# A change to a kernel

A Trainium2 kernel in raw Bass. Each change is traced through the code before it is run; then its result is given, and at the end why.

## The inputs

From the reference program:

~~~python
D_MODEL = 2048
BATCH = 1
SEQ = 128
DEPTH = 1
DEC_BATCH = 1
DEC_SEQ = 256
PAST_LEN = 128
GRID_W = 64
N_HEADS = 16
N_KV_HEADS = 4
HEAD_DIM = D_MODEL // N_HEADS
Q_WIDTH = N_HEADS * HEAD_DIM
KV_WIDTH = N_KV_HEADS * HEAD_DIM
HY_WIDTH = D_MODEL // 2
HY_SHORT_K = 3
HY_EMB_DIM = 33
HY_FILTER_HIDDEN = 64
HY_FAST_DECAY = 0.3
HY_SLOW_DECAY = 1.5
HY_DECAY_TARGET = 1e-2
N_BRANCH = 2
IN_WIDTH = Q_WIDTH + 2 * KV_WIDTH + 3 * HY_WIDTH + N_BRANCH * D_MODEL
N_EXPERTS = 16
EXPERT_FF = D_MODEL // 2
CAPACITY_FACTOR = 2
Q_BLOCK = 128
ROPE_THETA = 10000.0
NORM_EPS = 1e-6
kernel_name = 'hybrid_diffusion_attn_hyena_ec_step'
~~~

The reference program's inputs, by name, type and shape:

~~~text
x_prompt: float32 [1, 128, 2048]
x_sample: float32 [1, 256, 2048]
cache_k_ctx: float32 [1, 1, 128, 4, 128]
cache_v_ctx: float32 [1, 1, 128, 4, 128]
c: float32 [1, 2048]
c_ctx: float32 [2048]
w_ada: float32 [1, 2048, 12288]
b_ada: float32 [1, 12288]
g_pre_mix: float32 [1, 2048]
g_post_mix: float32 [1, 2048]
g_pre_ffn: float32 [1, 2048]
g_post_ffn: float32 [1, 2048]
w_in: float32 [1, 2048, 10240]
q_norm_g: float32 [1, 128]
k_norm_g: float32 [1, 128]
w_attn_o: float32 [1, 2048, 2048]
hy_conv_w: float32 [1, 3, 3072]
hy_conv_b: float32 [1, 3072]
hy_f1_w: float32 [1, 33, 64]
hy_f1_b: float32 [1, 64]
hy_sin_freq: float32 [1, 64]
hy_f2_w: float32 [1, 64, 64]
hy_f2_b: float32 [1, 64]
hy_f3_w: float32 [1, 64, 2048]
hy_skip: float32 [1, 1024]
w_hy_o: float32 [1, 1024, 2048]
w_out: float32 [1, 2048, 2048]
w_router: float32 [1, 2048, 16]
w_exp_gate: float32 [1, 16, 2048, 1024]
w_exp_up: float32 [1, 16, 2048, 1024]
w_exp_down: float32 [1, 16, 1024, 2048]
~~~

## The kernel

This version passes the check below. Parts that the changes do not touch are left out, as marked.

~~~python
from contextlib import ExitStack
import math
import numpy as np
import concourse.bass as bass
from concourse import mybir
F32 = mybir.dt.float32
ALU = mybir.AluOpType
ACT = mybir.ActivationFunctionType
AX_X = mybir.AxisListType.X
ds = bass.ds
P = 128
D = 2048
KT = D // P
NC_ = 512
HK = 8
TC, TL = 128, 256
# ... lines 17 to 24 left out
HYT = HYW // P
HYH = HYT // 2
# ... lines 27 to 46 left out
SHIFT1, SCALE1, GATE1, SHIFT2, SCALE2, GATE2 = range(6)
C_COND, C_BADA, C_GPRE1, C_GPOST1, C_GPRE2, C_GPOST2, C_CW, C_CB, C_SKIP = 0, 32, 128, 144, 160, 176, 192, 264, 288
N_COLS = 296
# ... lines 50 to 53 left out
def build(nc, x_prompt, x_sample, cache_k, cache_v, cols, w_ada, w_in_first, w_in, qk_g, w_attn_o, f1_w, f_vec, f2_w,
# ... lines 55 to 57 left out
    with ctx:
        def sb(name, n):
            return ctx.enter_context(nc.sbuf_tensor(name, [P, n], F32))
        def sem(name):
            return ctx.enter_context(nc.semaphore(name))
        def view(t, off, *dims):
            n = int(np.prod(dims))
            v = t[:, off:off + n]
            if len(dims) == 1:
                return v
            names = "abcd"[:len(dims)]
            return v.rearrange(f"p ({' '.join(names)}) -> p {' '.join(names)}",
                               **{k: d for k, d in zip(names[1:], dims[1:])})
        ring_t = sb("ring", 4 * HK * NC_)
        RA, RB, RC = sb("RA", MT * D), sb("RB", MT * D), sb("RC", MT * D)
        RE, RF, RG = sb("RE", 2 * MT * D), sb("RF", 3072), sb("RG", 2048)
        KC = sb("KC", N_COLS + N_TABS)
        MODS = sb("MODS", 192 + 64 + 64)
        SM = sb("SM", 184)
# ... lines 77 to 84 left out
        col = KC[:, 0:N_COLS]
        ident = KC[:, N_COLS + T_ID:N_COLS + T_ID + P]
# ... lines 87 to 91 left out
        gout = view(MODS, 256, 2, KT, 2)
        sums, picks = view(MODS, 64, P), view(MODS, 256, 62)
# ... lines 94 to 97 left out
        res = view(RA, 0, MT, D)
        hT = view(RB, 0, KT, T)
        facc = view(RB, 0, MT, D)
        xn = view(RC, 0, MT, D)
        Z = view(RC, 0, 3, 2, NC_)
        dft_t = view(RC, 3072, 2560)
        fwd_f, fwd_u, fwd_c = view(RC, 3072, 2, 2, P), view(RC, 3584, 2, TL), view(RC, 4096, 2, TC)
        inv_l, inv_c = view(RC, 4352, 2, 2, TL), view(RC, 5376, 2, TC)
# ... lines 106 to 110 left out
        hN = view(RE, 0, MT, D)
# ... lines 112 to 125 left out
        mix = view(RE, 0, MT, D)
        wr_amp = view(RG, 1024, 2, KT, 32)
        wr_shift = view(XX, 3072, 2, KT, NE)
        wr_sum, b_row = view(XX, 3584, 2 * NE), view(XX, 3616, 2, NE)
        g_rows = view(RE, 8192, 2, D)
        xeT = view(RE, 0, NE, KT, SLOTS)
        g2_rows = view(RE, 0, 2, D)
        ones2 = view(RE, 2 * D, P)
        f_g = view(RE, 2 * D + P, MT, D)
        sq_scr = view(RF, 0, D)
# ... lines 136 to 144 left out
        y_h = [view(RG, 1024, T), view(RE, 11776, T)]
        spare = [view(RE, 10752, TH), view(RE, 10944, TH), view(RA, 5760, TH)]
        early_w, late_w = [view(RC, 4096 + j * 512, HYH, P) for j in range(4)], \
            [view(RF, 1536, HYH, P), view(RF, 2048, HYH, P), view(RF, 2560, HYH, P), view(RG, 1536, HYH, P)]
        o_s1, o_s2, o_s3, o_s4 = (view(RE, j * 1536, HK, TH) for j in range(4))
# ... lines 150 to 155 stand in the diff
        w_s1, w_s2, w_s4 = (view(XX, j * 1024, HK, P) for j in range(3))
        w_t1, w_t2, w_t3 = (view(RB, j * 2048, HK, 2 * P) for j in range(3))
        selL = view(RF, 2048, 2, NE, CAPL)
# ... lines 159 to 162 left out
        rowbuf = view(RG, 0, NC_)
        condS = view(RG, 512, KT, 32)
        arg, rnd = view(RE, 11792, T), view(RF, 2048, T)
        tmp = view(RG, 1024, NC_)
        acc_c = [view(RG, 0, NC_), view(RG, NC_, NC_)]
        acc_b = [view(RG, 3 * NC_, NC_), view(RF, 2048, NC_)]
        cond = view(SM, 60, KT, 2)
        halves = picks[:, 30:32]
        rot = view(RG, 1536, 2, 2, HD)
        wr = view(RG, 0, KT, 32)
        ones = view(RG, 512, P)
        diag = view(RF, 2048, 2, NC_)
        lgr = view(RG, 512, T)
        selC = view(RG, 1280, NE, CAPC)
        sel1L, sel1C = view(RG, 768, 2, NE1 * CAPL), view(RG, 768 + 2 * NE1 * CAPL, NE1 * CAPC)
        sel2C = view(KC, 0, NE2 * CAPC)
        wk, cum = view(RG, 1280, T), view(RG, 1664, T)
        act_s, h_s = view(RF, 1536, NC_), view(RG, 0, 2, NC_)
        ss, ss_out = view(SM, 0, 12), view(SM, 0, 16)
        neghalf = view(SM, 124, 12)
        rstd = view(SM, 24, 12)
        rstd3 = view(SM, 24, MT, 4)
        mx = view(SM, 36, 2, 3)
        nb = view(SM, 42, 2, 3)
        rs = view(SM, 48, 2, 3)
        ri = view(SM, 54, 2, 3)
        AT = (1, 0, 2)
        TILES = (1, 2, 0)
        aff, vsel = view(SM, 56, 4, NE), view(SM, 136, MT, NE)
        smx = view(SM, 20, MT)
        m8 = view(SM, 12, 8)
        rstd_r, ss_r = view(SM, 48, MT), view(SM, 51, MT)
        PS = ctx.enter_context(nc.psum_tensor("PS", [P, 8, 512], F32))
        HY_B, H0, H1, B_Q0, B_Q, B_S, B_P, B_O = ((4, 5), (2, 3)), (3, 5), (4, 2), 5, 6, (0, 1), (0, 1), 6
        B_T, B_TR1 = (0, 1, 6, 7), (4, 5, 7)
# ... lines 198 to 203 stand in the diff
            return PS[p0:p1, b, off:off + n]
        def sums_of(b, p0=0, p1=P):
            return bank(7, P, MODS_AT, p0, p1) if 16 <= b < 20 else bank(6, P, 64, p0, p1)
        landed = [sem(f"landed{j}") for j in range(4)]
        blocks_used = sem("blocks_used")
        out_copied, out_added = sem("out_copied"), sem("out_added")
        hy_tile, qkv_tile, wo_tile = (sem(n) for n in ("hy_tile", "qkv_tile", "wo_tile"))
        unit, unit_read, unit_added, unit_weights, mixed = (
            sem(n) for n in ("unit", "unit_read", "unit_added", "unit_weights", "mixed"))
        piece_in = [sem(f"piece_in{j}") for j in range(12)]
        piece_used, gu_done, down_done = sem("piece_used"), sem("gu_done"), sem("down_done")
        small_in, x_in, filt_in, f3_in, dec_in, dft_in, inv_in, qk_in, cache_in, xres_in, wr_in = (
            sem(n) for n in ("small_in", "x_in", "filt_in", "f3_in", "dec_in", "dft_in", "inv_in", "qk_in",
                             "cache_in", "xres_in", "wr_in"))
        first_in, third_in, hT_ready = (sem(n) for n in ("first_in", "third_in", "hT_ready"))
        xs_in = [sem("xs_in0"), sem("xs_in1")]
        out_done = sem("out_done")
        cond_ready, rows_copied, cols_done = sem("cond_ready"), sem("rows_copied"), sem("cols_done")
        sumsq1, xn1, xn1_a = (sem(n) for n in ("sumsq1", "xn1", "xn1_a"))
        means, roots = sem("means"), sem("roots")
        tr1, tr1_v, tr1_a, f_rev0 = sem("tr1"), sem("tr1_v"), sem("tr1_a"), sem("f_rev0")
        f_mm, f_arg, f_sin, f_taps, f_tapmm = (sem(n) for n in ("f_mm", "f_arg", "f_sin", "f_taps", "f_tapmm"))
        f_sumdiff, f_dft, f_spec_a, f_spec_v = (sem(n) for n in ("f_sumdiff", "f_dft", "f_spec_a", "f_spec_v"))
        mod1_read, conv_free, conv_mid = sem("mod1_read"), sem("conv_free"), sem("conv_mid")
        u_ready, u_tr, u_cp, u_dft, z_ready, z_inv, yh_done = (
            sem(n) for n in ("u_ready", "u_tr", "u_cp", "u_dft", "z_ready", "z_inv", "yh_done"))
        qkv_raw, qk_done = sem("qkv_raw"), sem("qk_done")
        at_trk, at_kT, at_trq, at_qT, at_s, at_max, at_exp, at_norm, at_trp, at_pa, at_pb, at_o, at_oc = (
            sem(n) for n in ("at_trk", "at_kT", "at_trq", "at_qT", "at_s", "at_max", "at_exp", "at_norm",
                             "at_trp", "at_pa", "at_pb", "at_o", "at_oc"))
        sums_read, mod3_read = sem("sums_read"), sem("mod3_read")
        g_unit, g_copied, g_added = (sem(n) for n in ("g_unit", "g_copied", "g_added"))
# ... lines 236 to 243 stand in the diff
        lg_mm, lg_cp, lg_nat, lg_sub, lg_exp, aff_ready, aff_tr, v_ready, v_tr, sel_ready, sel2_ready = (
            sem(n) for n in ("lg_mm", "lg_cp", "lg_nat", "lg_sub", "lg_exp", "aff_ready", "aff_tr",
                             "v_ready", "v_tr", "sel_ready", "sel2_ready"))
        gat, gat_lv, gat_ca, gat2, gat2_a = (sem(n) for n in ("gat", "gat_lv", "gat_ca", "gat2", "gat2_a"))
        zeros, sg_ready, sg_cur, sg_tr = (sem(n) for n in ("zeros", "sg_ready", "sg_cur", "sg_tr"))
        facc_zero, xe_st, sc_st, e_silu, e_h, e_htr, e_hT, e_yc, e_sc, e_acc = (
            sem(n) for n in ("facc_zero", "xe_st", "sc_st", "e_silu", "e_h", "e_htr", "e_hT", "e_yc", "e_sc",
                             "e_acc"))
        y_half = sem("y_half")
        sumsq4, diag2_ready, g2_bc, g2_used, y_ready = (
            sem(n) for n in ("sumsq4", "diag2_ready", "g2_bc", "g2_used", "y_ready"))
# ... lines 255 to 348 left out
        def _(sp):
# ... lines 350 to 482 left out
            def first_expert():
                for q in range(1, PIECES):
# ... lines 485 to 495 left out
                    elif home == 11:
                        sp.wait_ge(wo_mul, 15)
                    elif home == 12:
                        sp.wait_ge(wo_mul, 16)
# ... lines 500 to 560 left out
            for m in range(MT):
                sp.wait_ge(y_ready, m + 1)
                dst = y_prompt if m == 0 else y_sample[(m - 1) * P:m * P, :]
                sp.dma_start(dst, res[:, m, :]).then_inc(out_done, 16)
            sp.wait_ge(out_done, 16 * (MT + 2))
        @blk.tensor
        def _(pe):
            mm, trp = nc.tensor.matmul, nc.tensor.transpose
# ... lines 569 to 589 left out
            def ada_sums(b, acc=acc_c):
                pe.wait_ge(acc_ready, b - 7)
                if b > 8:
                    pe.wait_ge(sums_read, b - 8)
                lo = 30 - 2 * (b - 8)
# ... lines 595 to 801 left out
            def queries(h):
                pe.wait_ge(qk_done, 2 + h // 4)
                if h == 1:
                    pe.wait_ge(sums_read, 8)
# ... lines 806 to 885 left out
            def qkv_units(i, j0, j1):
                n, w = qkv_at(i), IN_QKV + 2 * (i - 3)
                wa, wb = ring[:, n % 4], ring[:, (n + 1) % 4]
                lo, hi = slice(0, 2 * P), slice(2 * P, NC_)
# ... lines 890 to 894 left out
                for j in range(j0, j1):
# ... lines 896 to 918 left out
                    else:
                        pe.wait_ge(unit_weights, w + 2)
                        last = part(b, lambda k: hT[:, HK + k, 2 * P:T], lambda k: wb[:, k, lo], False)
# ... lines 922 to 943 left out
            def probabilities(h):
                pe.wait_ge(at_norm, h + 1)
                for kt in range(3):
                    for qt in range(2):
                        o = kt * 256 + qt * P
                        trp(bank(B_P[o // 512], P, o % 512), prob[:, qt * 384 + kt * P:qt * 384 + (kt + 1) * P], ident)
                trp(bank(B_P[1], P, 256), prob[:, 768:896], ident).then_inc(at_trp, 1)
            def attend(h):
# ... lines 952 to 957 left out
                for kt in range(3):
                    last = mm(bank(B_O, TL, TC), vcN[:, g] if kt == 2 else vN[:, 1 + kt, g],
# ... lines 960 to 1021 left out
            for t in range(KT):
# ... lines 1023 to 1029 left out
                    gate_units(0, 2, 4)
                elif t % 2 == 0:
                    gate_units(p, 0, 4)
# ... lines 1033 to 1042 stand in the diff
                    proj_units(p - 1, 4, 7)
                else:
                    gate_units(0, 4, 5)
# ... lines 1046 to 1103 left out
            def broadcast_gates(n0, b0, one, ready, done, used):
                for n in (n0, n0 + 1):
                    pe.wait_ge(ready, n + 1)
                    if n >= 2:
                        pe.wait_ge(used, n - 1)
                    mm(bank(b0 + n % 2), one, diag[:, n % 2, :], start=True, stop=True).then_inc(done, 1)
            def tile_columns(i):
                m = TILES[i]
                for c in range(4):
# ... lines 1113 to 1117 left out
                    for j in range(4):
                        last = trp(bank(B_T[c], P, j * P), res[:, m, paired(4 * c + j)], ident)
                    last.then_inc(tr2, 1)
            def tile_logits(i):
# ... lines 1122 to 1125 left out
                for k in range(KT):
                    g = k % 4
                    last = mm(bank(2, P, m * P, p0=32 * g, p1=32 * g + 32), wr_amp[:, min(m, 1), k, :],
                              rT[:, k, m * P:(m + 1) * P], start=k < 4, stop=k >= KT - 4)
                last.then_inc(lg_mm, 1)
            def context_half(q, h):
# ... lines 1132 to 1135 left out
                elif h == 0 and q >= 2:
                    pe.wait_ge(wo_mul, 4 * (q - 2) + 1)
# ... lines 1138 to 1144 left out
            def out_units(q, j0, j1):
                n, b0, b1 = N_WO + 2 * q, 0 if q == 3 else 4, 1 if q == 3 else 5
                wa, wb = ring[:, n % 4], ring[:, (n + 1) % 4]
                lo, hi = slice(0, 2 * P), slice(2 * P, NC_)
# ... lines 1149 to 1153 left out
                for j in range(j0, j1):
                    if j == 0:
                        if 0 < q < 3:
                            pe.wait_ge(wo_mul, 4 * q)
                        elif q == 3:
                            block_in(n)
                        last = part(b0, lambda k: mixT[:, k, P:2 * P], lambda k: wa[:, k, lo], True)
                    elif j == 1:
# ... lines 1162 to 1165 left out
                        last = part(b1, lambda k: mixT[:, HK + k, P:2 * P], lambda k: wb[:, k, lo], True)
# ... lines 1167 to 1174 left out
                    elif j == 4:
                        pe.wait_ge(unit_weights, IN_OUT + 3 * q + 2)
                        pe.wait_ge(out_copied, 3 * q + 2)
                        last = part(b0, lambda k: mixT[:, k, 2 * P:T],
                                    (lambda k: w_t3[:, k, :]) if q == 3 else (lambda k: wa[:, k, hi]), False)
                    elif j == 5:
                        pe.wait_ge(out_copied, 3 * q + 3)
                        last = part(b1, lambda k: w_s4[:, k, :], lambda k: wb[:, k, hi], False)
                    else:
                        pe.wait_ge(unit_weights, IN_OUT + 3 * q + 3)
                        pe.wait_ge(out_added, 3 * q + 2)
                        last = part(b0, lambda k: mixT[:, HK + k, 2 * P:T],
                                    (lambda k: w_t2[:, k, :]) if q == 3 else (lambda k: wb[:, k, lo]), False)
                    last.then_inc(unit, 1)
            for q in range(3):
                context_half(q, 0)
                if q == 0:
                    ada_sums(23)
                context_half(q, 1)
                if q == 0:
# ... lines 1195 to 1209 stand in the diff
            tile_columns(0)
            context_half(3, 1)
            tile_columns(1)
            tile_logits(0)
# ... lines 1214 to 1227 stand in the diff
            last.then_inc(v_tr, 1)
            def gather(k):
                if k >= 2:
# ... lines 1231 to 1235 left out
                for t in range(2):
                    mm(bank(b, n), res[:, 1 + t, kk], sel1L[:, t, :], start=t == 0, stop=t == 1)
                if k == 0:
                    pe.wait_ge(sel_ready, 3)
                mm(bank(2 + k % 2, NE1 * CAPC), res[:, 0, kk], sel1C, start=True, stop=True).then_inc(gat, 1)
            def gather_rest(k):
# ... lines 1242 to 1247 left out
                elif k > 1:
                    pe.wait_ge(gat2_a, k - 1)
                b, kk, n = 6 + k % 2, paired(k), NE2 * CAPL
# ... lines 1251 to 1256 stand in the diff
                pe.wait_ge(e_acc, p * 12 + 3)
                pe.wait_ge(sg_cur, p + 1)
                for m in range(MT):
                    last = trp(bank(4, P, m * P), sel_cur[:, m, :], ident)
# ... lines 1261 to 1269 left out
            def expert(e, pair=None, turn=None, at=3, rest=None, gates=False):
                first = at == 0
                def beside(t):
                    if pair is not None:
                        scatter(pair, t // MT, t % MT, t)
                    if gates and t < 4:
                        broadcast_gates(2 * t, 2, ones2, diag2_ready, g2_bc, g2_used)
# ... lines 1277 to 1287 left out
                for i in range(KT // 2):
                    landing(2 * i)
                    landing(2 * i + 1)
                    for k in range(2):
# ... lines 1292 to 1297 left out
                        for n in range(2):
                            for u in range(2):
                                last = mm(bank(n, p0=64 * u, p1=64 * u + SLOTS),
# ... lines 1301 to 1320 left out
                for n in range(2):
                    pe.wait_ge(e_h, e * 2 + (n + 1))
                    for j in range(4):
                        o, src, i_ = bank(2 + n, SLOTS, j * SLOTS), h_s[0:SLOTS, n, paired(j)], \
                            ident[0:SLOTS, 0:SLOTS]
                        last = mm(o, src, i_, start=True, stop=True) if j == 0 else trp(o, src, i_)
# ... lines 1327 to 1331 left out
                for k in range(HK):
                    landing(16 + k)
                    for i in range(2):
                        for u in range(2):
                            last = mm(bank(2 + i, p0=64 * u, p1=64 * u + SLOTS), hTe[:, k, :],
# ... lines 1337 to 1437 left out
        def _(act):
            A = nc.scalar.activation
            act.dma_start(col, cols).then_inc(small_in, 16)
# ... lines 1441 to 1454 left out
            A(xn[:, 0, :], xn[:, 0, :], ACT.Copy, scale=rstd[:, 0:1]).then_inc(xn1_a, 1)
# ... lines 1456 to 1459 left out
            A(cond, col[:, C_COND:C_COND + 32].rearrange("p (c k) -> p k c", c=2), ACT.Silu).then_inc(cond_ready, 1)
            for k in range(1, KT, 2):
                act.wait_ge(tr1, k + 1)
                A(hT[:, k, :], bank(B_TR1[k % 3], T), ACT.Copy).then_inc(tr1_a, 1)
            act.dma_start(dft_t[:, 0:1280], dft[:, 0:1280]).then_inc(dft_in, 16)
            def rows(used, src_bank, dst):
                act.wait_ge(blocks_used, used)
                A(dst, bank(src_bank), ACT.Copy).then_inc(rows_copied, 1)
            def context_spectrum(cs):
                act.wait_ge(f_dft, 2 * cs + 1)
                A(spec[:, 0, cs, 0:NC_], bank(2 * cs), ACT.Copy).then_inc(f_spec_a, 1)
            def even_part(n):
                act.wait_ge(f_dft, 5 + n)
                A(spec[:, 1, n // 2, n % 2 * NC_:(n % 2 + 1) * NC_], bank(2 * (n % 2)), ACT.Copy).then_inc(f_spec_a, 1)
# ... lines 1474 to 1490 left out
            def middle_tap(i):
                for j in range(4):
# ... lines 1493 to 1496 left out
                    A(hyT[:, ds(i * 4 + j, 1), :], bank(j, T), ACT.Identity,
                      bias=col[:, ds(i * 4 + (C_CB + j), 1)],
                      scale=col[:, ds(i * 4 + (C_CW + 24 + j), 1)]).then_inc(conv_mid, 1)
            def read_units(which, p, j0, j1):
# ... lines 1501 to 1507 left out
                for j in range(j0, j1):
# ... lines 1509 to 1520 left out
                    else:
                        A(to[j], bank(b[j % 2], TH), ACT.Copy).then_inc(unit_read, 1)
            def middle_taps(s):
                act.wait_ge(unit_read, unit_at("hyena", s, 6))
                for i in range(2):
                    tile = 2 * s + i
                    act.wait_ge(unit_added, sum_at("hyena", s, 12 if i else 11))
                    A(hyT[:, tile, :], y_f[s % 2][:, i, :], ACT.Identity, bias=col[:, C_CB + tile:C_CB + tile + 1],
                      scale=col[:, C_CW + 24 + tile:C_CW + 25 + tile]).then_inc(conv_mid, 1)
# ... lines 1530 to 1533 left out
            def u_copy(n, b):
                half, m = n // MT, n % MT
                act.wait_ge(u_tr, n + 1)
                A(uN[:, m, half * NC_:(half + 1) * NC_], bank(b), ACT.Copy).then_inc(u_cp, 1)
            def evict(i, m):
# ... lines 1539 to 1542 left out
                if i < 2:
                    A((kN, vN)[i][:, m, :], bank(m), ACT.Copy).then_inc(qkv_raw, 1)
                else:
                    A(qN[i - 2][:, :, m, :], bank(m).rearrange("p (h d) -> p h d", h=4), ACT.Copy).then_inc(qkv_raw, 1)
            def context_rows(i):
                act.wait_ge(qkv_tile, 6 + i - 2)
                A(qN[i - 2][:, :, 0, :], bank(0).rearrange("p (h d) -> p h d", h=4), ACT.Copy).then_inc(qkv_raw, 1)
            def latent_rows(i, j0, j1):
                q, lo, hi = qN[i - 2], slice(0, 2), slice(2, 4)
                to = (q[:, lo, 1, :], spare_q[0], q[:, hi, 1, :], q[:, hi, 2, :], spare_q[1], spare_q[2], q[:, lo, 2, :])
                for j in range(j0, j1):
# ... lines 1554 to 1556 left out
                    A(to[j], bank(Q_B[j % 2], 2 * P).rearrange("p (h d) -> p h d", h=2), ACT.Copy).then_inc(unit_read, 1)
# ... lines 1558 to 1572 left out
            def query_copy(h):
                act.wait_ge(at_trq, h + 1)
                A(qT, bank(B_Q if h else B_Q0, T), ACT.Copy).then_inc(at_qT, 1)
            def key_copy(g, b):
                act.wait_ge(at_trk, g + 1)
                A(kT[:, g, :], bank(b), ACT.Copy).then_inc(at_kT, 1)
# ... lines 1579 to 1622 left out
            def exponentials(h):
                act.wait_ge(at_max, h + 1)
                for t, (lo, hi) in enumerate(((0, 384), (384, 768), (768, 896))):
                    src = (bank(B_S[0], 384), bank(B_S[1], 384), bank(B_S[0], TC, 384))[t]
                    A(prob[:, lo:hi], src, ACT.Exp, bias=nb[:, h % 2, t:t + 1], scale=SCALE,
# ... lines 1628 to 1630 left out
            def head_out(h):
                act.wait_ge(at_o, h + 1)
                A(qN[h // 4][:, h % 4, :, :].rearrange("p m d -> p (m d)"), bank(B_O, T), ACT.Copy).then_inc(at_oc, 1)
# ... lines 1634 to 1637 left out
            for t in range(KT):
# ... lines 1639 to 1646 left out
                else:
                    read_units("gate", p, 4 if p else 5, 7)
                act.wait_ge(at_trp, t + 1)
# ... lines 1650 to 1655 stand in the diff
                elif p > 0:
                    read_units("proj", p - 1, 4, 7)
                else:
                    read_units("gate", 0, 4, 5)
# ... lines 1660 to 1665 stand in the diff
                n, b0, b1 = N_GA + 3 * p, A0[0], A0[1]
                act.wait_ge(mixed, KT + 2 * p)
                act.wait_ge(g_unit, 6 * p + 1)
                A(sig_a[0][:, 0:TH], bank(b0, TH), ACT.Copy).then_inc(g_copied, 1)
                act.wait_ge(g_unit, 6 * p + 3)
                A(sig_a[1][:, 0:TH], bank(b0, TH), ACT.Copy).then_inc(g_copied, 1)
                act.wait_ge(g_unit, 6 * p + 4)
                A(sig_a[1][:, TH:T], bank(b1, TH), ACT.Copy).then_inc(g_copied, 1)
# ... lines 1674 to 1679 left out
            def proj_quarters(p):
                n, b0, b1 = N_GA + 3 * p + 1, A1[0], A1[1]
                act.wait_ge(p_unit, 6 * p + 1)
                A(y_a[0][:, 0:TH], bank(b0, TH), ACT.Copy).then_inc(p_copied, 1)
                act.wait_ge(p_unit, 6 * p + 3)
                A(y_a[1][:, 0:TH], bank(b0, TH), ACT.Copy).then_inc(p_copied, 1)
                act.wait_ge(p_unit, 6 * p + 4)
                A(y_a[1][:, TH:T], bank(b1, TH), ACT.Copy).then_inc(p_copied, 1)
                act.wait_ge(blocks_used, by_pe(n))
                A(y_a[0][:, TH:T], bank(b0, TH), ACT.Copy).then_inc(p_copied, 1)
            for p in range(KT // 2):
# ... lines 1691 to 1696 stand in the diff
            for j in range(2):
                act.dma_start(wr.rearrange("p (c j) e -> p c j e", j=2)[:, :, j, 0:NE],
                              w_router.rearrange("(c p j) e -> p c j e", p=P, j=2)[:, :, j, :]).then_inc(wr_in, 16)
            def row_squares(i):
                m = TILES[i]
                act.wait_ge(res_ready, 4 * i + 4)
                A(sq_scr, res[:, m, :], ACT.Square, accum_out=ss_r[:, m:m + 1]).then_inc(sumsq_r, 1)
                act.drain()
            def columns_copy(i, parts):
                m = TILES[i]
                for c in range(parts):
                    act.wait_ge(tr2, 4 * i + c + 1)
                    A(rT[:, 4 * c:4 * c + 4, m * P:(m + 1) * P], bank(B_T[c]).rearrange("p (k t) -> p k t", k=4),
                      ACT.Copy).then_inc(tr2_a, 1)
# ... lines 1711 to 1716 left out
            def read_out(q):
                b0, b1, c = 0 if q == 3 else 4, 1 if q == 3 else 5, q * NC_
                for j, (b, m, at) in ((0, (b0, 1, c)), (2, (b0, 1, c + 2 * P)), (3, (b1, 2, c + 2 * P))):
                    act.wait_ge(unit, unit_at("out", q, j))
                    A(mix[:, m, at:at + 2 * P], bank(b, 2 * P), ACT.Copy).then_inc(out_copied, 1)
            def latent_squares(q):
                c = q * NC_
                act.wait_ge(out_added, 3 * q + 3)
                sum_squares(mix[:, 1, c:c + NC_], 4 + q)
                sum_squares(mix[:, 2, c + 2 * P:c + NC_], 8 + q)
# ... lines 1727 to 1743 left out
            A(lgr, bank(2, T), ACT.Copy).then_inc(lg_cp, 1)
# ... lines 1745 to 1758 left out
            def scatter_matrix(p):
                act.wait_ge(sg_tr, p + 1)
                A(s_cur, bank(4, T), ACT.Copy).then_inc(sc_st, 1)
            def expert(e, odd, turn=None, rest=None, first=False):
# ... lines 1763 to 1765 left out
                for n in range(2):
# ... lines 1767 to 1769 left out
                    A(act_s[0:SLOTS, :], bank(n, p1=SLOTS), ACT.Silu).then_inc(e_silu, 1)
# ... lines 1771 to 1777 left out
                for i in range(2):
                    act.wait_ge(down_done, e * 2 + (i + 1))
                    for u in range(2):
                        last = A(ye[64 * odd:64 * odd + SLOTS, 2 * i + u, :],
                                 bank(2 + i, p0=64 * u, p1=64 * u + SLOTS), ACT.Copy)
# ... lines 1783 to 1794 left out
            def last_two():
                e = NE - 2
                for d in range(2):
                    if d:
                        scatter_matrix(NE // 2 - 1)
                    for n in range(2):
# ... lines 1801 to 1803 left out
                        A(act_s[0:SLOTS, :], bank(n, p1=SLOTS), ACT.Silu).then_inc(e_silu, 1)
                def outputs(c, d):
                    act.wait_ge(down_done, 2 * e + 2 * c + (d + 1))
                    for u in range(1 if c == 3 and d == 1 else 2):
                        last = A(ye[64 * d:64 * d + SLOTS, c, u * 2 * P:(u + 1) * 2 * P],
                                 bank(B_DOWN[c][d], 2 * P, p0=64 * u, p1=64 * u + SLOTS), ACT.Copy)
# ... lines 1810 to 1824 left out
        def _(pool):
# ... lines 1826 to 1834 left out
            def inv_root(src_sem, n, cols_, done):
# ... lines 1836 to 1902 left out
            g_.memset(ones, 1.0).then_inc(wr_zero, 1)
# ... lines 1904 to 1949 left out
        def _(dve):
            V = nc.vector
            ts_, tt, stt = V.tensor_scalar, V.tensor_tensor, V.scalar_tensor_tensor
            def mean_square(sem_in, n_in, cols_, width, done):
                dve.wait_ge(sem_in, n_in)
                ts_(ss[:, 0:cols_], ss[:, 0:cols_], 1.0 / width, EPS, ALU.mult, ALU.add).then_inc(done, 1)
# ... lines 1956 to 1988 left out
            def absorb(n):
                for b in range(absorbed[0], n):
                    dve.wait_ge(cols_done, b + 1)
                    if b == 8:
                        V.tensor_copy(sums, sums_of(b)).then_inc(sums_read, 1)
                    else:
                        tt(sums, sums, sums_of(b), ALU.add).then_inc(sums_read, 1)
# ... lines 1996 to 2003 left out
            def gains(dst, part, gain, add, times=None):
                stt(out=dst, in0=mod[:, part * KT:(part + 1) * KT, :], scalar=add if times is None else times,
                    in1=col[:, gain:gain + KT].unsqueeze(2).to_broadcast([P, KT, 2]),
                    op0=ALU.add if times is None else ALU.mult, op1=ALU.mult)
            def modulate_a(i):
                dve.wait_ge(cols_done, 2 * i + 2)
                for part in (SHIFT1, SCALE1):
                    lo = part * KT + 4 * i
# ... lines 2012 to 2025 left out
            for m in range(MT):
# ... lines 2027 to 2029 left out
                tt(hN[:, m, 0:HYW], hN[:, m, 0:HYW], hN[:, m, HYW:D], ALU.subtract).then_inc(f_sumdiff, 1)
# ... lines 2031 to 2227 left out
            def qk_ready():
                dve.drain()
                V.memset(SM[:, 121:122], 0.0).then_inc(qk_done, 1)
# ... lines 2231 to 2376 left out
            def proj_weights(p):
# ... lines 2378 to 2381 left out
                lo, hi = slice(0, HYH), slice(HYH, HYT)
                c1, c2 = slice(c, c + P), slice(c + P, c + 2 * P)
                tt(w[0], b[:, lo, c2], b[:, lo, c1], ALU.subtract)
                dve.drain()
                tt(b[:, lo, c2], b[:, hi, c2], b[:, lo, c2], ALU.subtract)
                tt(w[1], b[:, hi, c2], w[0], ALU.subtract).then_inc(unit_weights, 1)
# ... lines 2388 to 2434 left out
            def merge_attn(p, j):
# ... lines 2436 to 2441 left out
                stt(out=sig_a[j], in0=sig_a[j], scalar=1.0, in1=y_a[j], op0=ALU.add, op1=ALU.mult)
# ... lines 2443 to 2453 left out
            for t in range(KT):
# ... lines 2455 to 2465 left out
                if t == 1:
                    query_means(3)
                elif 2 <= t < 5:
# ... lines 2469 to 2474 stand in the diff
                elif t == 7:
                    qk_ready()
                if t % 2 == 0:
# ... lines 2478 to 2499 left out
            dve.wait_ge(at_oc, NH)
            merge(KT // 2 - 1)
            dve.drain()
# ... lines 2503 to 2508 stand in the diff
                if p == 0:
                    head_forms(3)
# ... lines 2511 to 2567 left out
            def add_out(q, part):
                b0, b1, c = 0 if q == 3 else 4, 1 if q == 3 else 5, q * NC_
                lo, hi = slice(c, c + 2 * P), slice(c + 2 * P, c + NC_)
                if part == 11:
                    dve.wait_ge(unit, unit_at("out", q, 1))
                    dve.wait_ge(out_copied, 3 * q + 1)
                    d, b = mix[:, 1, lo], b1
                elif part == 22:
                    dve.wait_ge(unit, unit_at("out", q, 4))
                    dve.wait_ge(out_copied, 3 * q + 3)
                    d, b = mix[:, 2, hi], b0
                else:
                    dve.wait_ge(unit, unit_at("out", q, 5))
                    dve.wait_ge(out_copied, 3 * q + 2)
                    d, b = mix[:, 1, hi], b1
                tt(d, d, bank(b, 2 * P), ALU.add).then_inc(out_added, 1)
            out_forms()
# ... lines 2585 to 2591 stand in the diff
            V.memset(SM[:, 121:122], 0.0).then_inc(mod3_read, 1)
            def diagonals(which, n, ready):
                q, c = n // 2, n % 2
                for j in range(4):
                    last = ts_(diag[:, n % 2, j * P:(j + 1) * P], ident,
                               gout[:, which, 4 * q + j, c:c + 1], None, ALU.mult)
                last.then_inc(ready, 1)
            def gate_rows(which, dst, b0, ready, bc, used, n0=0, n1=8):
                if n0 == 0:
                    diagonals(which, 0, ready)
                    diagonals(which, 1, ready)
                for n in range(n0, n1):
                    dve.wait_ge(bc, n + 1)
                    V.tensor_copy(dst[:, n % 2, (n // 2) * NC_:(n // 2 + 1) * NC_]
                                  .rearrange("x (h p j) -> x h j p", h=2, j=2),
                                  bank(b0 + n % 2).rearrange("x (h j p) -> x h j p", h=2, j=2)).then_inc(used, 1)
                    if n + 2 < 8:
# ... lines 2609 to 2641 stand in the diff
                gated_out(q, 2)
            out_weights(2)
            dve.wait_ge(wr_in, 32)
            for c in range(2):
                tt(wr_amp[:, c, :, :], wr[:, :, :], amp[:, 1, :, c].unsqueeze(2).to_broadcast([P, KT, 32]), ALU.mult)
                tt(wr_shift[:, c, :, :], wr[:, :, 0:NE],
                   mod[:, SHIFT2 * KT:(SHIFT2 + 1) * KT, c].unsqueeze(2).to_broadcast([P, KT, NE]), ALU.mult)
# ... lines 2649 to 2652 left out
            def residual(i):
# ... lines 2654 to 2657 left out
                ts_(smx[:, m:m + 1], smx[:, m:m + 1], 0.25 / D, EPS, ALU.mult, ALU.add).then_inc(means, 1)
                dve.wait_ge(roots, MEAN_OUT + i + 1)
                for c in range(4):
                    cs = slice(c * NC_, (c + 1) * NC_)
                    stt(out=res[:, m, cs], in0=mix[:, m, cs], scalar=rstd[:, m:m + 1], in1=res[:, m, cs],
# ... lines 2663 to 2691 left out
            ts_(ss_r, ss_r, 1.0 / D, EPS, ALU.mult, ALU.add).then_inc(means, 1)
# ... lines 2693 to 2695 left out
            for m in range(MT):
                stt(out=aff[:, AT[m], :], in0=PS[:, 3, m * NE:(m + 1) * NE], scalar=rstd_r[:, m:m + 1],
# ... lines 2698 to 2700 left out
            def over_experts(v):
                return v.unsqueeze(2).to_broadcast([P, MT, NE])
# ... lines 2703 to 2713 left out
            for r in range(CAPL // 8):
                n = 2 * NE if r < CAPC // 8 else NE
                src = bank(4, TL, p1=n) if r == 0 else wk[0:n, 0:TL]
                V.max(m8[0:n, :], src)
                dve.drain()
                V.match_replace(wk[0:n, 0:TL], m8[0:n, :], src, -1.0)
                dve.drain()
            w2, c2 = wk[0:2 * NE, 0:TL], cum[0:2 * NE, 0:TL]
# ... lines 2722 to 2729 left out
            def selection_c(e0, e1):
                n = e1 - e0
                tt(selC[:, e0:e1, :], vsel[:, AT[0], e0:e1].unsqueeze(2).to_broadcast([P, n, CAPC]),
                   slot_no[:, 0:CAPC].unsqueeze(1).to_broadcast([P, n, CAPC]), ALU.is_equal)
            def selection_l(e0, e1):
                n = e1 - e0
                for t in range(2):
                    tt(selL[:, t, e0:e1, :], vsel[:, AT[1 + t], e0:e1].unsqueeze(2).to_broadcast([P, n, CAPL]),
                       slot_no.unsqueeze(1).to_broadcast([P, n, CAPL]), ALU.is_equal)
# ... lines 2739 to 2770 left out
            def products(e, n):
                dve.wait_ge(e_silu, e * 2 + (n + 1))
                tt(h_s[0:SLOTS, n, :], act_s[0:SLOTS, :], bank(n, p0=64, p1=64 + SLOTS), ALU.mult).then_inc(e_h, 1)
# ... lines 2774 to 2795 left out
            V.memset(SM[:, 121:122], 0.0).then_inc(e_acc, 3)
# ... lines 2797 to 2825 left out
            def mean_root(m):
# ... lines 2827 to 2829 left out
                ts_(smx[:, m:m + 1], smx[:, m:m + 1], 1.0 / D, EPS, ALU.mult, ALU.add).then_inc(means, 1)
# ... lines 2831 to 2849 left out
def tables():
# ... lines 2851 to 2867 left out
    def positions(L):
# ... lines 2869 to 2874 left out
        lo, hi = math.log(1e-2) / 1.5, math.log(1e-2) / 0.3
# ... lines 2876 to 2949 left out
~~~

## The check

Each version is built for the chip and then run in the instruction-level simulator with its race detector on. The run must end, and the outputs must be finite and agree with the reference within bounds. A version can fail by a data race, a semaphore race, a deadlock, NaN or inf, wrong values, a read of memory that it has not written, or a refusal by the build. The simulator fills memory that was never written with NaN and refuses most reads of bytes that still belong to an earlier tile.

## Change 1, to the kernel above

~~~diff
--- before.py
+++ after.py
@@ -150,6 +150,7 @@
         q_s1, q_s2, q_s3, q_s4 = (view(RC, j * 1024, HK, P) for j in range(4))
         q_t1, q_t2 = (view(RA, 2048 + j * 2048, HK, 2 * P) for j in range(2))
         sq_row = view(RG, 1408, HD)
+        gate_1, gate_row = view(SM, 136, 2, KT), view(RG, 1408, P)
         spare_q = [view(t, off, 2, HD) for t, off in ((RE, 11776), (RE, 12032), (RF, 2816))]
         g_w1, g_w2, g_w4 = (view(RA, j * 1024, HK, P) for j in range(3))
         p_w1, p_w2, p_w4 = view(RA, 3072, HK, P), view(RE, 10752, HK, P), view(RG, 1024, HK, P)
@@ -198,6 +199,7 @@
         B_DOWN = ((2, 3), (0, 1), (2, 3), (0, 1))
         A0, A1 = (3, 5), (4, 0)
         MODS_AT = 384
+        gate_rows_in = nc.dram_tensor("gate_rows", (2 * KT, P), F32).ap()
         Q_B = (1, 2)
         SEVEN = range(3, 6)
         def bank(b, n=512, off=0, p0=0, p1=P):
@@ -236,8 +238,8 @@
         p_unit, p_copied, p_added = (sem(n) for n in ("p_unit", "p_copied", "p_added"))
         sig_ready, forms = sem("sig_ready"), sem("forms")
         one_ready, ada_used, acc_ready = sem("one_ready"), sem("ada_used"), sem("acc_ready")
-        wo_mul, diag_ready, g_bc, g_used = (
-            sem(n) for n in ("wo_mul", "diag_ready", "g_bc", "g_used"))
+        wo_mul, gate_cols, gate_turned, gate_in = (
+            sem(n) for n in ("wo_mul", "gate_cols", "gate_turned", "gate_in"))
         wr_zero, wr_split, b_mm, b_copied = (sem(n) for n in ("wr_zero", "wr_split", "b_mm", "b_copied"))
         res_ready, sumsq3, sumsq_r, tr2, tr2_v, tr2_a = (
             sem(n) for n in ("res_ready", "sumsq3", "sumsq_r", "tr2", "tr2_v", "tr2_a"))
@@ -1033,10 +1035,19 @@
                 else:
                     gate_units(p, 4 if p else 5, 7)
                     if t > 4 and t % 4 == 1:
+                        if t == 9:
+                            pe.wait_ge(gate_cols, 2)
                         ada_sums(15 + t // 4)
                 probabilities(t)
                 if t < KT - 1:
                     queries(t + 1)
+                if t == 2:
+                    pe.wait_ge(sums_read, 8)
+                    trp(bank(7, P, MODS_AT), sums, ident).then_inc(gate_turned, 1)
+                elif t == 7:
+                    pe.wait_ge(gate_cols, 1)
+                    pe.wait_ge(sums_read, 9)
+                    trp(bank(7, P, MODS_AT, p1=2 * KT), gate_1.rearrange("p c k -> p (c k)"), ident).then_inc(gate_turned, 1)
                 if t % 2:
                     proj_units(p, 0, 4)
                 elif p > 0:
@@ -1195,15 +1206,10 @@
                     pe.wait_ge(sums_read, 16)
                     trp(bank(6, P, 64), sums, ident).then_inc(cols_done, 1)
                     out_units(0, 0, 2)
-                if q < 2:
-                    broadcast_gates(4 * q, 6, ones, diag_ready, g_bc, g_used)
-                else:
+                if q == 2:
                     pe.wait_ge(wr_split, 2)
-                    pe.wait_ge(g_used, 8)
                     mm(bank(6, 2 * NE), ones, wr_sum, start=True, stop=True).then_inc(b_mm, 1)
                 out_units(q, 0 if q else 2, 4)
-                if q < 2:
-                    broadcast_gates(4 * q + 2, 6, ones, diag_ready, g_bc, g_used)
                 out_units(q, 4, 7)
             out_units(3, 0, 7)
             context_half(3, 0)
@@ -1214,14 +1220,19 @@
             tile_columns(2)
             tile_logits(1)
             tile_logits(2)
+            def idle_products(n):
+                for _ in range(n):
+                    mm(bank(7, TL), ident, res[:, 0, 0:TL], start=True, stop=True)
             pe.wait_ge(lg_cp, 1)
             for m in range(MT):
                 last = mm(bank(3, NE, m * NE), lgr[:, m * P:(m + 1) * P], sel16, start=True, stop=True)
             last.then_inc(lg_nat, 1)
+            idle_products(4)
             pe.wait_ge(aff_ready, 1)
             for t in range(2):
                 last = trp(bank(4, P, t * P, p1=2 * NE), aff[:, 2 * t:2 * t + 2, :].rearrange("p a e -> p (a e)"), ident)
             last.then_inc(aff_tr, 1)
+            idle_products(11)
             pe.wait_ge(v_ready, 1)
             for t in range(2):
                 last = trp(bank(5, 2 * NE, t * 2 * NE), cum[0:2 * NE, t * P:(t + 1) * P], ident[0:2 * NE, 0:2 * NE])
@@ -1251,6 +1262,7 @@
                 for t in range(2):
                     mm(bank(b, n), res[:, 1 + t, kk], selL[:, t, NE1:NE, :], start=t == 0, stop=t == 1)
                 mm(bank(b, NE2 * CAPC, n), res[:, 0, kk], sel2C, start=True, stop=True).then_inc(gat2, 1)
+            idle_products(3)
             gather(0)
             gather(1)
             def scatter_matrix(p):
@@ -1650,6 +1662,9 @@
                 A(probT[:, 0:512], bank(B_P[0]), ACT.Copy).then_inc(at_pa, 1)
                 if t < KT - 1:
                     query_copy(t + 1)
+                if t == 8:
+                    act.wait_ge(gate_turned, 2)
+                    A(gate_row[0:2 * KT, :], bank(7, P, MODS_AT, p1=2 * KT), ACT.Copy).then_inc(gate_cols, 1)
                 if t % 2:
                     read_units("proj", p, 0, 4)
                     half_tanh(p)
@@ -1660,6 +1675,9 @@
                     query_squares(3)
                 if t == 3:
                     query_squares(4)
+                elif t == 9:
+                    act.wait_ge(gate_cols, 2)
+                    act.dma_start(gate_rows_in, gate_row[0:2 * KT, :]).then_inc(gate_in, 16)
             head_out(NH - 1)
             read_units("proj", KT // 2 - 1, 4, 7)
             def gate_quarters(p):
@@ -1691,6 +1709,9 @@
                 gate_quarters(p)
                 proj_quarters(p)
             act.wait_ge(mixed, 2 * KT)
+            act.wait_ge(gate_in, 16)
+            act.dma_start(g_rows, gate_rows_in.rearrange("(o c k) p -> o c (k p)", o=1, c=2).to_broadcast([P, 2, D]))\
+                .then_inc(gate_in, 16)
             act.dma_start(res[:, 0, :], x_prompt).then_inc(xres_in, 16)
             act.dma_start(res[:, 1:3, :], x_sample.rearrange("(m p) d -> p m d", p=P)).then_inc(xres_in, 16)
             act.wait_ge(wr_zero, 1)
@@ -2469,6 +2490,16 @@
                     qk_rotate(3, t - 2)
                 elif 5 <= t < 8:
                     qk_rotate(4, t - 5)
+                if t == 3:
+                    dve.wait_ge(gate_turned, 1)
+                    tt(gate_1.rearrange("p c (b j) -> p b j c", j=4),
+                       bank(7, P, MODS_AT).rearrange("p (j b c) -> p b j c", j=4, c=2)[:, 0:4],
+                       col[:, C_BADA + 32:C_BADA + 48].rearrange("p (b j) -> p b j", j=4).unsqueeze(3)
+                       .to_broadcast([P, 4, 4, 2]), ALU.add)
+                    dve.drain()
+                    stt(out=gate_1, in0=gate_1, scalar=0.5,
+                        in1=col[:, C_GPOST1:C_GPOST1 + KT].unsqueeze(1).to_broadcast([P, 2, KT]),
+                        op0=ALU.mult, op1=ALU.mult).then_inc(gate_cols, 1)
                 if t == 4:
                     qk_ready()
                     query_means(4)
@@ -2503,6 +2534,7 @@
             fourth_weights(N_GA, g_w2, g_w4)
             head_forms(1)
             head_forms(2)
+            dve.wait_ge(gate_in, 16)
             for p in range(KT // 2):
                 n = N_GA + 3 * p
                 add_11(sig_a, g_unit, p, A0[1], g_copied, g_added)
@@ -2585,7 +2617,6 @@
             out_weights(0)
             absorb(24)
             read_sums()
-            gains(gout[:, 0], GATE1, C_GPOST1, 0.0, 0.5)
             gains(amp[:, 1], SCALE2, C_GPRE2, 1.0)
             gains(gout[:, 1], GATE2, C_GPOST2, 0.0)
             dve.drain()
@@ -2609,33 +2640,37 @@
                         diagonals(which, n + 2, ready)
                 dve.drain()
             dve.wait_ge(wr_zero, 1)
+            def natural(x):
+                return x.rearrange("x (h p j) -> x h p j", p=P, j=2)
+            def turned(c, cols_):
+                return g_rows[:, c, cols_].rearrange("x (h j p) -> x h p j", p=P, j=2)
             def gated_out(q, m):
                 lo, hi = slice(q * NC_, q * NC_ + 2 * P), slice(q * NC_ + 2 * P, (q + 1) * NC_)
                 qs = slice(q * NC_, (q + 1) * NC_)
                 done = 4 * q + (0 if q < 3 else -1)
                 if m == 0:
                     dve.wait_ge(sumsq3, 4 * q + 1 if q < 3 else 16)
-                    tt(mix[:, 0, qs], bank(2 + q % 2), g_rows[:, 0, qs], ALU.mult).then_inc(wo_mul, 1)
+                    if q == 0:
+                        dve.wait_ge(gate_in, 32)
+                    tt(natural(mix[:, 0, qs]), natural(bank(2 + q % 2)), turned(0, qs), ALU.mult).then_inc(wo_mul, 1)
                 elif m == 1:
                     dve.wait_ge(sumsq3, done + 2)
-                    tt(mix[:, 1, qs], mix[:, 1, qs], g_rows[:, 1, qs], ALU.mult).then_inc(wo_mul, 1)
+                    tt(natural(mix[:, 1, qs]), natural(mix[:, 1, qs]), turned(1, qs), ALU.mult).then_inc(wo_mul, 1)
                 else:
                     dve.wait_ge(sumsq3, done + 3)
-                    tt(mix[:, 2, hi], mix[:, 2, hi], g_rows[:, 1, hi], ALU.mult).then_inc(wo_mul, 1)
+                    tt(natural(mix[:, 2, hi]), natural(mix[:, 2, hi]), turned(1, hi), ALU.mult).then_inc(wo_mul, 1)
                     dve.wait_ge(sumsq3, done + 4)
-                    tt(mix[:, 2, lo], bank(0 if q == 3 else 4, 2 * P), g_rows[:, 1, lo], ALU.mult).then_inc(wo_mul, 1)
+                    tt(natural(mix[:, 2, lo]), natural(bank(0 if q == 3 else 4, 2 * P)), turned(1, lo), ALU.mult).then_inc(wo_mul, 1)
             for q in range(2):
                 if q > 0:
                     out_weights(q)
                 third_out(q)
                 if q == 0:
                     add_out(q, 11)
-                gate_rows(0, g_rows, 6, diag_ready, g_bc, g_used, 4 * q, 4 * q + 2)
                 gated_out(q, 0)
                 if q > 0:
                     add_out(q, 11)
                 fourth_out(q)
-                gate_rows(0, g_rows, 6, diag_ready, g_bc, g_used, 4 * q + 2, 4 * q + 4)
                 add_out(q, 22)
                 add_out(q, 12)
                 gated_out(q, 1)
~~~

### Trace

1. Hunks in order.
 - Views: `gate_1` on SM 136..168, `gate_row` on RG 1408..1536.
 - A DRAM tensor `gate_rows` of 32 x 128.
 - Semaphores `gate_cols`, `gate_turned`, `gate_in` replace `diag_ready`, `g_bc`, `g_used`.
 - PE attention loop: a wait at t=9, transposes into bank 7 columns 384..512 at t=2 and t=7.
 - PE output loop: four broadcasts and one wait on `g_used` go.
 - PE routing: `idle_products` into bank 7, 4 + 11 + 3 times.
 - ACT: copy at t=8, store at t=9, broadcast load into `g_rows` (RE 8192..12288) after `mixed`.
 - DVE: gate columns at t=3, a wait on `gate_in`, no `gains(gout[:, 0]...)`, permuted products in `gated_out`.

2. Does the first transpose see blocks 8..11? `pe.wait_ge(sums_read, 8)`: block b is absorbed with count b-7, so 8 means blocks 8..15. Block 8 is a `tensor_copy` of all of `sums`, so every row is written. GATE1 is part 2, columns 4096..6143, which is blocks 8..11 of 512. The data are there.

3. Are the indices right? `lo = 30 - 2 * (b - 8)` puts the two conditions at row 2*(b-8)+c of a 32-row group, and j selects the group. The view `"p (j b c) -> p b j c"` with j=4, c=2 has b=16, and `[:, 0:4]` takes blocks 8..11. The output view has strides 4, 1, 16, so k = 4b+j. The bias `C_BADA + 32` is part 2. Then `stt` forms (x * 0.5) * `C_GPOST1`, as the removed `gains(..., GATE1, C_GPOST1, 0.0, 0.5)` did. Each operand of the add has three free dimensions and only one of its tensor inputs is in PSUM. `dve.drain()` stands between the add and its reader, as the Trainium skill's VectorE page requires some ordering for a same-engine read after write.

4. Semaphore counts. `gate_turned`: PE gives 1 at t=2 and 2 at t=7; DVE waits 1 at t=3, ACT waits 2 at t=8. `gate_cols`: DVE gives 1, PE waits 1 at t=7 before its second transpose, ACT gives 2 only after `gate_turned` 2. No other increment can meet the waits. `gate_in`: the store gives 16, ACT waits 16 before it issues the load, and the load gives the rest to 32. A partial count of 16 cannot mix the two DMAs.

5. Bank 7 between the transposes. The first trip is written at t=2 and read by DVE at t=3. `ada_sums(16)` at t=5 writes the same columns; its printed waits are `acc_ready` 9, whose increment is left out, and `sums_read` 8, which does not cover the DVE read. What else orders it? `probabilities(4)` on PE waits `at_norm` 5 before t=5. If DVE normalises head 4 in its iteration 4, that is after the t=3 read. The line that increments `at_norm` is left out. The two are at least a whole head apart, and only an unusual lookahead of DVE would open this; it stays a residual doubt.

6. The second trip: `pe.wait_ge(sums_read, 9)` shows that DVE has read block 16 out of bank 7 before the transpose overwrites it. ACT reads it at t=8, and PE waits `gate_cols` 2 at t=9 before `ada_sums(17)`. Closed. The first transpose reads `sums`, which absorbing block 16 rewrites; that needs `cols_done` from a later PE instruction, and PE matmuls complete in order.

7. Can t=7 deadlock? PE waits `sums_read` 9 before `proj_units(3, 0, 4)`. Block 16 was issued at t=5, so DVE has the data. Which DVE iteration calls `absorb(17)` is left out. The old code needed it by `ada_sums(17)` at t=9. If it came behind work needing PE's tail of t=7 there would be a cycle; the printed lines do not show one. ACT at t=8 waits for the t=7 transpose, which is earlier on PE, so that wait closes. At t=9 PE waits for ACT's t=8 copy, which stands after `query_copy(9)`, fed by PE's t=8.

8. `gate_row` bytes. `sq_row` is the same RG 1408..1536, but ACT's last printed `query_squares` is at t=3, and the copy is at t=8 on the same engine, with `act.drain()` between them. `y_h[0]` is RG 1024..1408 and stops short; `acc_b` and `late_w` begin at 1536. `p_w4` is RG 1024..2048, and `dve.wait_ge(gate_in, 16)` stands before the `p` loop that forms the later weights, so the store has read its source. The store itself waits `gate_cols` 2, the completion of the copy. `gate_1` shares only with `vsel` among the printed views, and that is used much later.

9. Does the broadcast load overwrite anything live? RE 8192..12288 overlaps `p_w2` (10752..11776) and `spare_q`. ACT waits `mixed` 2*KT = 32, with KT + 2p at the start of pass p, so 32 follows the last pass and its projection products. `mix` and `o_s1..o_s4` end at 6144. Some RE views are left out. The source `(o c k) p -> o c (k p)` merges contiguous rows, and a repeated source is allowed for a DMA.

10. Layout in `gated_out`. The old copy sent bank element (h, j, p) to (h, p, j). Now `natural` indexes the product as (h, p, j) and `turned` reads (h, j, p) at 512q + 128(2h+j) + p, which is gate k = 4q+2h+j. For a 256-column half h is 1, so the pairing holds. Condition 0 serves m=0 and condition 1 the latents. DVE's wait for 32 is before the first product, and the others follow on that queue.

11. Removed waits. The `b_mm` product writes bank 6 without `g_used`; with the broadcasts gone, bank 6's last printed use is the `sums` transpose read by DVE in `read_sums()`. DVE reaches `wr_amp` after that, and PE waits `wr_split` 2, whose increment is left out but whose name belongs to that split. `ones` comes from `g_.memset(ones, 1.0)` with `wr_zero`, which DVE still waits for. `diag` is still made for the second gate with `diag2_ready`.

12. `idle_products` writes bank 7 and nobody reads the result. Bank 7 is `B_T[3]`; are its column copies finished? `tile_logits(2)` consumes all of `rT`, so `lg_mm` and then `lg_cp`, which PE awaits, follow those copies. `res[:, 0]` is complete, since tile 0 was transposed by `tile_columns(2)`. The later gathers into bank 7 follow on PE in order with `start=t == 0`. No increment moves, since each `last.then_inc` precedes the idle calls.

13. Weighing: arithmetic, layouts, semaphore counts and DMA ordering all close. The riskiest new access is the transposing of the gate through bank 7, closed on its second trip by `pe.wait_ge(gate_cols, 2)` and on the first, in this trace, through the head-by-head order of `at_norm`. Next is the wait for `sums_read` 9 at t=7, a possible deadlock if the hidden absorb is late. No certain fault appears, so the forecast is a pass, with a race or a deadlock as the lesser possibilities.

Verdict before the run: it passes the check (chance of passing: 75 in 100).

### Result

The version passed the check. It also gave the right result on a Trainium2 chip.

## Why change 1 passed

A near version failed with a data race:

~~~text
RaceCondition: Single-core race (core 0)
WRITE(RG) without proper synchronization with prior op READ(RG) that updates gate_in to 16, but this WRITE only waited on gate_in >= 0. The prior op is SDMA packets on HWDGE queue of Activation (qActDynamicHW) engines 0,1,2,3,4,5,6,7,8,9,10,11,12,13,14,15 (#10 on engine 0).
Prior Instruction I-8208 : ACT DMACopy wait:S[gate_cols]>=2 out=[dt.float32@gate_rows_set:[[128, 32], [1, 128]]] in=[dt.float32@RG_set+1408:[[2048, 32], [1, 128]]] queue=qActDynamicHW mode=Copy oob_is_err=True cce_op=AluOpType.bypass single_packet=False ant_dge_precooked=True  update:S[gate_in]+=16
[cut]
~~~

From that version to this one:

~~~diff
--- before.py
+++ after.py
@@ -1676,8 +1676,9 @@
                 if t == 3:
                     query_squares(4)
+                elif t == 9:
+                    act.wait_ge(gate_cols, 2)
+                    act.dma_start(gate_rows_in, gate_row[0:2 * KT, :]).then_inc(gate_in, 16)
             head_out(NH - 1)
             read_units("proj", KT // 2 - 1, 4, 7)
-            act.wait_ge(gate_cols, 2)
-            act.dma_start(gate_rows_in, gate_row[0:2 * KT, :]).then_inc(gate_in, 16)
             def gate_quarters(p):
                 n, b0, b1 = N_GA + 3 * p, A0[0], A0[1]
@@ -2534,4 +2535,5 @@
             head_forms(1)
             head_forms(2)
+            dve.wait_ge(gate_in, 16)
             for p in range(KT // 2):
                 n = N_GA + 3 * p
~~~

The easiest break is the new store out of `gate_row`, RG 1408..1536. A DMA's source stays in use until its completion count arrives, and `p_w4`, RG 1024..2048, covers those columns.

In this version `dve.wait_ge(gate_in, 16)` stands before the `p` loop. The load cannot have added to `gate_in` by itself, since ACT issues it only after `act.wait_ge(gate_in, 16)`. So 16 means that the whole store has landed, as the Trainium skill's DMA page says of a full count.

The near version's message shows what happens without it: the store I-8208, reading RG from 1408, against a WRITE of RG that "only waited on gate_in >= 0". The cut message does not name the writer; it is likely a DVE write of `p_w4`, because the added wait is on DVE just before that loop.

The near version also issued the store after `read_units("proj", KT // 2 - 1, 4, 7)`. Moving it to t = 9 starts the read earlier and likely shortens the wait, but orders no DVE write by itself. The move alone and the wait alone were not run. The store's own input is held by `act.wait_ge(gate_cols, 2)`.

The rule that decides, a wait on the store's completion before its source is overwritten, comes from the message.

The trace in hindsight. The forecast was right. Step 8 decided it: it found that `p_w4` covers `gate_row` and closed the overlap with `dve.wait_ge(gate_in, 16)`. Step 13 ranked bank 7 above that place, though the near version broke at RG. One detail of step 12 is false: `tile_logits(2)` does not consume all of `rT`, since a call reads only `rT[:, k, m * P:(m + 1) * P]`, the columns of one tile. The three calls together read all of it, and they precede the idle products on PE, so the step's conclusion stands.

Step 5 rested on the left-out increment of `at_norm`, step 7 on the left-out `absorb` calls, step 9 on unseen RE views, and step 11 on the left-out increment of `wr_split`. The passing run settles for the simulator step 7's possible deadlock and the race left open in step 5. The chip's right result shows no harm there in that run.

To carry over. When a new DMA stores from a reused SBUF range, find the next compute write of those bytes on every engine and check that it is ordered after the store's completion, by its own wait or through an engine that has waited; a wait by the issuing engine alone does not hold another engine back.
